# A change to a kernel

A Trainium2 kernel in raw Bass. Each change is traced through the code before it is run; then its result is given, and at the end why.

## The inputs

From the reference program:

~~~python
D_MODEL = 1024
BATCH = 1
SEQ = 1024
DEPTH = 2
DEC_BATCH = 8
DEC_SEQ = 8
PAST_LEN = 8192
PAGE_SIZE = 128
HEAD_DIM = 64
A_WIDTH = D_MODEL // 4
B_WIDTH = D_MODEL // 2
C_WIDTH = D_MODEL - A_WIDTH - B_WIDTH
A_HEADS = A_WIDTH // HEAD_DIM
B_HEADS = B_WIDTH // HEAD_DIM
B_KV_HEADS = B_HEADS // 2
C_HEADS = C_WIDTH // HEAD_DIM
MIX_WIDTH = A_WIDTH + B_WIDTH + C_WIDTH
IDX_HEADS = 8
IDX_DIM = 64
TOPK_MAX = 256
Q_BLOCK = 128
ROT_DIM = HEAD_DIM // 4
ROPE_THETA = 500000.0
MLSTM_CHUNK = 64
DECAY_LORA = 64
AAA_LORA = 64
GATE_LORA = 128
RWKV_LN_EPS = 64e-5
NORM_EPS = 1e-6
D_FF = ((8 * D_MODEL + 767) // 768) * 256
A_SPLITS = (A_WIDTH, A_WIDTH, A_WIDTH, A_WIDTH, 2 * A_HEADS)
B_SPLITS = (B_WIDTH, B_KV_HEADS * HEAD_DIM, B_KV_HEADS * HEAD_DIM,
            IDX_HEADS * IDX_DIM, IDX_DIM, IDX_HEADS)
C_SPLITS = (C_WIDTH, C_WIDTH, C_WIDTH, DECAY_LORA, AAA_LORA, GATE_LORA)
A_PROJ = sum(A_SPLITS)
B_PROJ = sum(B_SPLITS)
C_PROJ = sum(C_SPLITS)
~~~

The reference program's inputs, by name, type and shape:

~~~text
x_prompt: float32 [1, 1024, 1024]
x_sample: float32 [8, 8, 1024]
cache_k: float32 [2, 640, 128, 4, 64]
cache_v: float32 [2, 640, 128, 4, 64]
cache_idx_k: float32 [2, 640, 128, 64]
state_mlstm_C: float32 [2, 8, 4, 64, 64]
state_mlstm_n: float32 [2, 8, 4, 64]
state_mlstm_m: float32 [2, 8, 4]
state_rwkv_shift: float32 [2, 8, 1024]
state_rwkv_S: float32 [2, 8, 4, 64, 64]
page_table: int32 [8, 64]
norm_mix: float32 [2, 1024]
w_in: float32 [2, 1024, 3664]
mlstm_gate_b: float32 [2, 8]
mlstm_norm: float32 [2, 256]
rwkv_mu: float32 [2, 1024]
rwkv_w0: float32 [2, 256]
rwkv_w2: float32 [2, 64, 256]
rwkv_a0: float32 [2, 256]
rwkv_a2: float32 [2, 64, 256]
rwkv_g2: float32 [2, 128, 256]
rwkv_k_k: float32 [2, 256]
rwkv_k_a: float32 [2, 256]
rwkv_r_k: float32 [2, 4, 64]
rwkv_ln_w: float32 [2, 256]
rwkv_ln_b: float32 [2, 256]
w_out: float32 [2, 1024, 1024]
norm_ffn: float32 [2, 1024]
w_gate: float32 [2, 1024, 2816]
w_up: float32 [2, 1024, 2816]
w_down: float32 [2, 2816, 1024]
norm_final: float32 [1024]
~~~

## The kernel

This version passes the check below. Parts that the changes do not touch are left out, as marked.

~~~python
from contextlib import ExitStack
import math
import numpy as np
import concourse.bass as bass
from concourse import mybir
F32 = mybir.dt.float32
U32 = mybir.dt.uint32
I32 = mybir.dt.int32
BF16 = mybir.dt.bfloat16
ALU = mybir.AluOpType
ACT = mybir.ActivationFunctionType
AX = mybir.AxisListType.X
P = 128
D = 1024
KT = D // P
SEQ = 1024
DEPTH = 2
DB = 8
DT = 8
NS = DB * DT
# ... lines 21 to 23 left out
HD = 64
# ... lines 25 to 32 left out
TOPK = 256
PAGE = 128
NPAGES = 64
# ... lines 36 to 61 left out
    def sb(self, name, shape, dt=F32):
        return self.ctx.enter_context(self.nc.sbuf_tensor(name, shape, dt, allow_name_mangling=True))
    def ps(self, name, shape):
        return self.ctx.enter_context(self.nc.psum_tensor(name, shape, F32, allow_name_mangling=True))
    def sem(self, name):
        s = self.nc.alloc_semaphore(name=f"{name}_{self.nc.next_id()}")
        self.sems.append(s)
        return s
# ... lines 70 to 79 left out
    def __init__(self, eng, sem, base=0):
        self.eng, self.sem, self.base, self.n = eng, sem, base, 0
# ... lines 82 to 93 left out
RUN = 4
# ... lines 95 to 106 left out
def stage_front(nc, l, io, sc, const):
# ... lines 108 to 121 left out
    table = io["cache_idx_k"].rearrange("l n (c o) d -> (l n c) (o d)", o=RUN)
    RING = 6
    PIECES = 8
    TURNED = PIECES * DB
    NJ = TURNED + DB
    START, RATE = 10, 4
    ENDED = START + NJ // RATE
# ... lines 129 to 134 stand in the diff
        nT = st.sb("nT", [P, KT, ROWS])
        ws = st.sb("w_small", [P, KT, SMALL])
        wb = [st.sb(f"w_in{b}", [P, KT, 512]) for b in range(2)]
        g = st.sb("g_mix", [P, D])
        xn = [st.sb(f"xn{b}", [P, D]) for b in range(2)]
# ... lines 140 to 149 left out
        pages = st.sb("pages", [P, 2 * DB], I32)
        pf = st.sb("pages_f", [P, 2 * DB])
        lq = st.sb("layer_run", [P, 1])
        idx = st.sb("idx", [P, PIECES, 2 * DB], U32)
        ring = [st.sb(f"ik{n}", [P, 2, RUN, HD]) for n in range(RING)]
        qa = st.sb("iq_all", [P, 2, 4, NS])
        iq = st.sb("iq_diag", [P, DB, 2, IH, DT])
        ikn = st.sb("ik_new", [HD, NS])
# ... lines 158 to 164 stand in the diff
        cand = st.sb("cand", [P, 1], I32)
        keep = st.sb("keep", [P, 1], I32)
        zero = st.sb("zero", [P, 1])
        one = st.sb("one", [P, 1])
        cnt = st.sb("counts", [P, BITS + 1])
        fin = st.sb("above_equal", [P, 2])
        lim = st.sb("limits", [P, 5])
        ends = st.sb("page_ends", [P, NPAGES // 2 + 1])
        pp = [st.ps(f"pp{i}", [P, 512]) for i in range(2)]
        ptx = st.ps("p_turn", [P, 4, P])
        acc = st.ps("p_score", [P, 512])
        pt = [st.ps(f"pt{i}", [P, 4, P]) for i in range(2)]
        pi = [st.ps(f"pi{i}", [P, 512]) for i in range(2)]
        ptot, pfin = acc[:, 0:BITS + 1], acc[:, 64:72]
        ident, masks = const["ident"], const["masks"]
# ... lines 180 to 186 left out
        (pages_l, idx_r, zeroed, i_loaded, iq_r, kt_p, kt_r, i_p, i_r, w_p, placed) = (st.sem(n) for n in (
            "pages_loaded", "idx_ready", "zeroed", "index_loaded", "iq_ready", "kT_psum", "kT_ready", "idx_psum", "relu_ready", "sum_psum", "score_placed"))
        got = [st.sem(f"got{n}") for n in range(RING)]
        (counted, total, fin_c, fin_p, ranked, rank_p, ends_r, table_r, out_stored) = (st.sem(n) for n in (
            "counted", "total", "final_counted", "final_total", "ranked", "rank_total", "ends_ready", "table_ready", "table_stored"))
        with nc.Block() as block:
            @block.sync
            def _(sp):
# ... lines 195 to 233 left out
                def load_index():
# ... lines 235 to 241 left out
                    with nc.allow_non_contiguous_dma(reason="a few words"):
                        for f in range(2):
                            for h in range(IH):
                                r = HD * f + DT * h
                                sp.dma_start(iwc[r:r + DT, 0, :], sc["iw"][S:S + NS, h:h + 1].rearrange("(b t) o -> t (b o)", t=DT)).then_inc(i_loaded, 16)
# ... lines 247 to 252 left out
                def copy_shift():
                    all_stored(last_unit[FIRST_A - 1])
                    sp.dma_start(sc["prev"][0:1, :], io["zeros"][0:1, :]).then_inc(fixed, 16)
                    sp.dma_start(sc["prev"][S:S + NS, :].rearrange("(b t) n -> b t n", t=DT)[:, 0, :], layer(io["state_rwkv_shift"], l)).then_inc(fixed, 16)
                    sp.dma_start(io["p_rwkv_shift"][bass.ds(l, 1)].rearrange("o b n -> (o b) n"), sc["pc"][S - 1:S, :]).then_inc(fixed, 16)
                    sp.dma_start(io["s_rwkv_shift"][bass.ds(l, 1)].rearrange("o b n -> (o b) n"),
                                 sc["pc"][S:S + NS, :].rearrange("(b t) n -> b t n", t=DT)[:, DT - 1, :]).then_inc(fixed, 16)
# ... lines 260 to 289 left out
                sp.dma_start(sc["page_counts"][:, 0:NPAGES // 2 + 1], ends[0:NS, :]).then_inc(out_stored, 16)
                sp.dma_start(sc["page_counts"][:, NPAGES // 2 + 1:], ends[NS:P, 1:]).then_inc(out_stored, 16)
                ranks = sc["ranks"].rearrange("(q f g) k -> f q (g k)", f=2, g=NPAGES // 2)
                sp.wait_ge(table_r, 1)
                for f in range(2):
                    sp.dma_start(ranks[f], eq[f * NS:(f + 1) * NS, 0:HALF]).then_inc(out_stored, 16)
# ... lines 296 to 298 left out
                    sp.wait_ge(t_stored[b], 16 * NTURN // 2)
            @block.gpsimd
            def _(pool):
                pool.memset(iq[:, :, :, :, :], 0.0).then_inc(zeroed, 1)
                pool.memset(pk[:, :], 0.0).then_inc(zeroed, 1)
# ... lines 304 to 310 stand in the diff
                        pool.indirect_dma_start(ring[J % RING][:, f, :, :].rearrange("p o d -> p (o d)"), None, table,
                                                bass.IndirectOffsetOnAxis(ap=idx[:, m, 2 * b + f:2 * b + f + 1], axis=0)).then_inc(got[J % RING], 16)
            @block.tensor
            def _(pe):
                def turn_in(o):
# ... lines 316 to 318 left out
                    for k in range(KT):
                        ins = pe.transpose(pt[k // 4][:, k % 4, :], xn[o % 2][:, k * P:(k + 1) * P], ident[:, :])
# ... lines 321 to 352 left out
                    for j in range(TURNS[c]):
                        ins = pe.transpose(ptx[:, j, :], v[:, j * P:(j + 1) * P], ident[:, :])
                    ins.then_inc(turned, 1)
                def turn(J):
                    pe.wait_ge(got[J % RING], 32 * (J // RING + 1))
# ... lines 358 to 368 stand in the diff
                        pe.wait_ge(kt_r, 2 * J + 2)
                        ins = pe.matmul(pi[J % 2][:, :], iq[:, b, :, :, :].rearrange("p a h t -> p (a h t)"), kt[J % 2][:, :, :], start=True, stop=True)
                    else:
# ... lines 372 to 393 stand in the diff
                    if u == START:
                        pe.wait_ge(nT_ready, 2 * TILES)
                        turn(0)
                        turn(1)
# ... lines 398 to 404 stand in the diff
                        pe.matmul(ptot[:, k:k + 1], pair, cnt[:, k:k + 1], start=True, stop=True).then_inc(total, 1)
                    elif k == BITS + 2:
                        pe.wait_ge(fin_c, 1)
                        pe.matmul(pfin[:, 0:2], pair, fin[:, :], start=True, stop=True)
                        pe.matmul(pfin[:, 2:3], below, fin[:, 1:2], start=True, stop=True).then_inc(fin_p, 1)
# ... lines 410 to 419 left out
            def _(act):
                def square(o):
# ... lines 422 to 426 left out
                    act.activation(stat[:, o, 1:2], stat[:, o, 0:1], ACT.Sqrt, bias=const["eps"][:, 0:1], scale=1.0 / D).then_inc(root, 1)
                def turn_in(o):
                    t = ORDER[o]
                    act.wait_ge(xT_psum, 2 * o + 2)
                    act.activation(nT[:, 4:8, t * P:(t + 1) * P], pt[1][:, :, :], ACT.Copy).then_inc(nT_ready, 1)
                def evict(u):
# ... lines 433 to 438 left out
                    if t == NT and c != IK:
                        act.wait_ge(zeroed, 3)
                        act.activation(pr[u % PR][0:NS, 0:256], pp[u % 2][0:NS, 0:256], ACT.Copy)
                        act.activation(pr[u % PR][0:NS, 256:512], pp[u % 2][NS:P, 0:256], ACT.Copy).then_inc(chunk_out, 1)
                    else:
# ... lines 444 to 461 stand in the diff
                        copy_kt(J + 2)
                def step(u):
                    if 1 <= u < TILES - 1:
                        square(u + 1)
# ... lines 466 to 482 left out
            def _(dve):
# ... lines 484 to 488 left out
                def turn_in(o):
                    t = ORDER[o]
                    dve.wait_ge(xT_psum, 2 * o + 1)
                    dve.tensor_copy(nT[:, 0:4, t * P:(t + 1) * P], pt[0][:, :, :]).then_inc(nT_ready, 1)
# ... lines 493 to 526 left out
                def place_indices():
# ... lines 528 to 531 left out
                    chain(dve.tensor_scalar(lq[:, :], const["lrow"][:, :], 1.0 / RUN, None, ALU.mult))
                    chain(dve.tensor_scalar(pf[:, :], pf[:, :], float(PAGE // RUN), lq[:, 0:1], ALU.mult, ALU.add))
# ... lines 534 to 536 left out
                def lay_queries():
# ... lines 538 to 540 left out
                    for f in range(2):
                        r = slice(HD * f, HD * f + HD)
                        for e in range(2):
                            dve.tensor_copy(iq[r, :, f, :, :].rearrange("p b (j e) t -> p e j b t", e=2)[:, e], qa[r, e, :, :].rearrange("p j (b t) -> p j b t", t=DT))
                        dst = pk[r, :].rearrange("p (b x) -> p b x", x=P + DT)[:, :, f * NS:f * NS + DT]
                        ins = dve.tensor_tensor(dst, masks[r, PICK:PICK + 1, f * DT:(f + 1) * DT].to_broadcast([HD, DB, DT]), iwc[r, 1, :].unsqueeze(2).to_broadcast([HD, DB, DT]), ALU.mult)
                    ins.then_inc(iq_r, 1)
                def copy_kt(J):
# ... lines 549 to 555 stand in the diff
                        dst = s[:, 0:HALF].rearrange("p (g c m o) -> p m o g c", g=32, c=SUB, m=PIECES)[:, m]
                        ins = dve.tensor_copy(dst, acc[:, :].rearrange("p (o g c) -> p o g c", o=RUN, g=32))
                    else:
                        ins = dve.tensor_copy(s[:, HALF:], acc[:, 0:NS])
                    ins.then_inc(placed, 1)
                def piece(J):
                    if J + 2 < TURNED:
                        copy_kt(J + 2)
                    if J and J % DB == 0:
                        place(J // DB - 1)
                def count(k, value):
                    dve.tensor_scalar(hit, s[:, :], value, 0.0, ALU.is_ge, ALU.add, accum_out=cnt[:, k:k + 1]).then_inc(counted, 1)
                def settle(k):
                    dve.wait_ge(total, k + 1)
                    if k == 0:
                        chain(dve.tensor_scalar(thr[:, :], ptot[:, 0:1], TOPK - 0.5, -1.0, ALU.is_lt, ALU.mult))
                    else:
                        chain(dve.scalar_tensor_tensor(out=keep[:, :], in0=ptot[:, k:k + 1], scalar=TOPK - 0.5, in1=bit_f[:, k - 1:k], op0=ALU.is_ge, op1=ALU.mult))
# ... lines 574 to 584 left out
                def write_tables():
# ... lines 586 to 610 left out
                    dve.tensor_scalar(ends[:, 1:], rank[:, 0:HALF].rearrange("p (g k) -> p g k", k=PAGE)[:, :, PAGE - 1], lim[:, 3:4], None, ALU.add).then_inc(ends_r, 1)
# ... lines 612 to 647 left out
def stage_mlstm(nc, l, io, sc, const):
    H1 = HD + 1
    CHAINED = 21
    def group(seqs, W, tiles, row0, tag):
        G, L = seqs, W // seqs
        with Stage(nc) as st:
# ... lines 654 to 704 left out
            with nc.Block() as block:
# ... lines 706 to 718 left out
                def _(dve):
                    dve.memset(v1[:, :, :], 1.0).then_inc(made, 1)
                    dve.tensor_copy(sel[:, :, :], ident[0:AH, 0:AH].unsqueeze(2).to_broadcast([AH, AH, P])).then_inc(made, 1)
# ... lines 722 to 746 left out
            def body(i):
# ... lines 748 to 763 left out
                with nc.Block() as block:
# ... lines 765 to 837 left out
                    def _(act):
                        def tile(t, b_):
# ... lines 840 to 842 left out
                            act.activation(qk[:, :, :], pq[:, :, 0:W], ACT.Copy).then_inc(qk_r, 1)
                            act.activation(og[0:W, 0, :], a[0:W, 3 * AW:4 * AW], ACT.Exp, scale=-1.0).then_inc(og_e, 1)
                            act.wait_ge(absd, at(absd, 1))
                            act.activation(fr[:, 1, :], fr[:, 0, :], ACT.Exp, scale=-1.0).then_inc(exped, 1)
# ... lines 847 to 856 left out
                            act.activation(dn[0:W, 2, :], dn[0:W, 1, :], ACT.Sqrt, bias=const["eps"][0:W, 0:1], scale=1.0 / HD).then_inc(rt_r, 1)
                        each_tile(act, tile)
                    @block.vector
                    def _(dve):
                        def tile(t, b_):
# ... lines 862 to 900 left out
                            dve.tensor_tensor(dg[:, :, :], ident[0:AH, 0:AH].unsqueeze(2).to_broadcast([AH, AH, G]),
                                              dec[:, :].unsqueeze(1).to_broadcast([AH, AH, G]), ALU.mult).then_inc(dd, 1)
# ... lines 903 to 907 left out
                            dve.scalar_tensor_tensor(out=kw[0:W, :, :], in0=a[0:W, AW:2 * AW].rearrange("p (h d) -> p h d", d=HD), scalar=HD ** -0.5,
                                                     in1=col[0:W, 1, :].unsqueeze(2).to_broadcast([W, AH, HD]), op0=ALU.mult, op1=ALU.mult).then_inc(kw_r, 1)
# ... lines 910 to 988 left out
def stage_rwkv(nc, l, io, sc, const):
    CHAINED = 30
    def group(seqs, W, tiles, row0, tag):
# ... lines 992 to 997 left out
        with Stage(nc) as st:
# ... lines 999 to 1092 left out
            def body(i):
# ... lines 1094 to 1110 left out
                with nc.Block() as block:
# ... lines 1112 to 1125 left out
                    def _(act):
                        def tile(t, b):
# ... lines 1128 to 1134 left out
                            act.activation(lT[:, :, :], bk[0][:, 0:2 * W].rearrange("p (a t) -> p a t", a=2), ACT.Copy).then_inc(lora_T, 1)
                            act.wait_ge(lora_o, at(lora_o, 2))
                            act.activation(gg[0:W, :], bk[2][0:W, 0:CW], ACT.Copy).then_inc(g_out, 1)
# ... lines 1138 to 1147 left out
                            for n, b_ in enumerate((5, 6, 7, 0)):
                                act.wait_ge(tT_p, at(tT_p, n + 1))
                                act.activation(tT[:, n, :, :], hw(bk[b_], HD), ACT.Copy).then_inc(tT_r, 1)
                            act.wait_ge(var_r, at(var_r, 1))
                            act.activation(sm[0:W, 5, :], sm[0:W, 4, :], ACT.Sqrt, bias=const["lneps"][0:W, 0:1], scale=1.0 / HD).then_inc(std_r, 1)
# ... lines 1153 to 1397 left out
    at = [0] * len(costs)
# ... lines 1399 to 1411 left out
def rwkv_strand(nc, st, l, io, sc, const, bk):
# ... lines 1413 to 1454 left out
    ident, masks = const["ident"], const["masks"]
# ... lines 1456 to 1482 left out
        one = lambda n: layer(io[n], l)[0, :] if len(io[n].shape) == 2 else layer(io[n], l).rearrange("a b -> (a b)")
# ... lines 1484 to 1509 left out
    def scalar(act):
        for t in range(NT):
# ... lines 1512 to 1519 left out
            act.activation(lT[:, :, :], bk[0][:, 0:2 * W].rearrange("p (a t) -> p a t", a=2), ACT.Copy).then_inc(lora_T, 1)
# ... lines 1521 to 1524 left out
            act.activation(gg[:, :], bk[2][:, 0:CW], ACT.Copy).then_inc(g_out, 1)
# ... lines 1526 to 1536 left out
            for n, b_ in enumerate((1, 2, 3, 0)):
                act.wait_ge(tT_p, at(tT_p, n + 1))
                act.activation(tT[:, n, :, :], hw(bk[b_], HD), ACT.Copy).then_inc(tT_r, 1)
# ... lines 1540 to 1543 left out
            for j in range(1, levels):
                act.wait_ge(Y_p, at(Y_p, j))
                act.activation(Y[:, :, :], hw(bk[2]), ACT.Copy).then_inc(Y_r, 1)
# ... lines 1547 to 1549 left out
            act.activation(U[:, :, :], hv(bk[1]), ACT.Copy).then_inc(U_r, 1)
            act.wait_ge(W_p, at(W_p, 1))
            act.activation(GT[:, :, :], hw(bk[3], HD), ACT.Copy).then_inc(W_r, 1)
            yield
            act.wait_ge(W_p, at(W_p, 2))
            act.activation(Wv[:, :, :], hv(bk[2]), ACT.Copy).then_inc(W_r, 1)
# ... lines 1556 to 1559 left out
            act.activation(y[:, :, :], hv(bk[0]), ACT.Copy).then_inc(y0_r, 1)
# ... lines 1561 to 1563 left out
            act.activation(sm[:, 5, :], sm[:, 4, :], ACT.Sqrt, bias=const["lneps"][:, 0:1], scale=1.0 / HD).then_inc(std_r, 1)
# ... lines 1565 to 1783 left out
def dsa_strand(nc, st, l, io, sc, const, bk):
# ... lines 1785 to 1790 left out
    ALL = sum(width(i) for i in TOPPED)
# ... lines 1792 to 1806 left out
    rl = [st.sb(f"relu{b}", [P, SEQ]) for b in range(2)]
    acc = st.sb("score", [P, ALL])
# ... lines 1809 to 1814 left out
    one = st.sb("one", [P, 1])
    bit = st.sb("bit", [P, BITS], I32)
    bit_f = st.sb("bit_value", [P, BITS])
    sums = st.sb("sign_sums", [P, NACT])
# ... lines 1819 to 1828 left out
    ident, masks = const["ident"], const["masks"]
    po, pt = bk[3], bk[2]
# ... lines 1831 to 1922 left out
    def scalar(act):
        def relu(n):
# ... lines 1925 to 1927 left out
            for m, (c0, cw) in enumerate(seen(i)):
                g = chunk0[n] + m
                act.wait_ge(idx_p, g + 1)
                act.activation(rl[n % 2][:, c0:c0 + cw], bk[g % 4][:, 0:cw], ACT.Relu, scale=HD ** -0.5).then_inc(idx_r, 1)
        def sign(k):
            n, i = NDVE + k, TOPPED[NDVE + k]
            act.activation(rank[:, off[i]:off[i] + width(i)], acc[:, off[i]:off[i] + width(i)], ACT.Sign, bias=cand[:, n:n + 1].bitcast(F32), scale=-1.0, accum_out=sums[:, k:k + 1]).then_inc(signed, 1)
        def expo(H):
# ... lines 1936 to 1939 left out
            act.activation(pr[H % 2][:, 0:width(i)], s[H % 2][:, 0:width(i)], ACT.Exp, bias=mx[i % 2][:, 2, h:h + 1], scale=HD ** -0.5, accum_out=mx[i % 2][:, 3, h:h + 1]).then_inc(p_r, 1)
        def turned(H, m):
# ... lines 1942 to 1947 left out
            act.activation(pT[H % 2][:, c0:c0 + cw], pt[:, 0:cw], ACT.Copy).then_inc(pt_r, 1)
# ... lines 1949 to 1971 left out
    def vector(dve):
        chain = Chain(dve, chain_s)
        part = lambda t, i: t[:, off[i]:off[i] + width(i)]
        def weigh(n):
            i, h = IDX[n]
            a, w = part(acc, i), iw[:, 1, i, h:h + 1]
            dve.wait_ge(idx_r, chunk0[n + 1])
            if h == 0:
                ins = dve.tensor_scalar(a, rl[n % 2][:, 0:width(i)], w, None, ALU.mult)
            else:
                ins = dve.scalar_tensor_tensor(out=a, in0=rl[n % 2][:, 0:width(i)], scalar=w, in1=a, op0=ALU.mult, op1=ALU.add)
            ins.then_inc(idx_used, 1)
            dve.wait_ge(idx_used, n + 1)
            if h == IH - 1:
                last = acc[:, off[i] + i * P:off[i] + width(i)]
                chain(dve.tensor_tensor(last, last, masks[:, CAUSAL_QK, :], ALU.add))
# ... lines 1988 to 2015 left out
        def pick(n, k):
# ... lines 2017 to 2044 left out
        def finish(i):
# ... lines 2046 to 2049 left out
            dve.tensor_tensor(o[i % 2][:, :, :], po[:, :].rearrange("p (h d) -> p h d", d=HD), mx[i % 2][:, 4, :].unsqueeze(2).to_broadcast([P, BH, HD]), ALU.mult).then_inc(o_r, 1)
# ... lines 2051 to 2127 left out
GQ = 16
QGROUPS = NS // GQ
NSLOT = 2 + TOPK
PAGE_PART = 32
def attend_strand(nc, st, l, io, sc, const, bk):
    table = io["cache_kv"].rearrange("l n s w -> (l n s) w")
    KW = KVH * HD
    R = GQ * BH
    NKEY = TOPK + NS
    LANES = 4
    W = R // LANES
    STEP = W + BH
    PER = GQ // LANES
    UNITS = 2 * QGROUPS
    UQ = GQ // 2
    BATCHES = PER // 2
    RING = 18
    LAG = 15
# ... lines 2146 to 2158 stand in the diff
    k_idx = st.sb("kv_idx", [P, NS, 2], U32)
    kv = [st.sb(f"kv_sel{n}", [P, 2, 2 * KW]) for n in range(RING)]
    qs = st.sb("q_all", [P, 4, NS])
    kn = st.sb("k_new", [P, 2, NS])
    vn = st.sb("v_new", [NS, KW])
    qd = st.sb("q_diag", [P, 2, GQ * STEP])
    qf = st.sb("q_rows", [P, 2, R])
    pd = st.sb("p_diag", [P, 2, GQ * STEP])
    pn = st.sb("p_new", [NS, R])
    kt = [st.sb(f"kT{b}", [P, 2, TOPK]) for b in range(2 * LANES)]
    bias = st.sb("bias", [P, NKEY])
    held = st.sb("held", [P, 1])
    S = [st.sb(f"S{b}", [P, NKEY]) for b in range(2)]
# ... lines 2172 to 2175 left out
    pt = [bk[b][:, :].rearrange("p (a n) -> p a n", a=2) for b in range(2)]
    pS = bk[2]
    pP = bk[3][:, 0:3 * P].rearrange("p (a n) -> p a n", a=3)
    pb = bk[3][:, 3 * P:3 * P + NS + 1]
    pO = bk[4][0:R, 0:KW].rearrange("r (k d) -> r k d", k=KVH)
    p_found = bk[5][:, 0:2 * (PAGE + 2)].rearrange("p (f k) -> p f k", f=2)
    ident, masks = const["ident"], const["masks"]
    (loaded, t_loaded, zeroed, turned_c, parted, pick_r, found_p, found_u, k_ready, bias_p, biased, q_r, kt_p, kt_r, qk, mx_r, e_r, pT_p, pd_r, v_used, o_p, y_r, chain_s) = (st.sem(n) for n in (
# ... lines 2184 to 2189 stand in the diff
    JOBS = NS + LAG - LANES + 2
    probs_at = {UQ * (u + 1) + LANES + 2: u for u in range(UNITS)}
    out_at = {UQ * (u + 1) - LANES + LAG: u for u in range(UNITS)}
# ... lines 2193 to 2203 stand in the diff
        yield
        for n in range(GQ):
            yield
        for j in range(JOBS):
            if j - 1 in out_at:
                u = out_at[j - 1]
                sp.wait_ge(y_r, u + 1)
                for n in range(UQ * u, UQ * (u + 1)):
                    row = SEQ + token(n)
                    q = token(n) % GQ
# ... lines 2214 to 2217 left out
    def gpsimd(pool):
        for n in range(NS):
            if n % LANES == 0:
                pool.wait_ge(k_ready, n // LANES + 1)
            if n >= RING:
                pool.wait_ge(v_used, (n - RING) // LANES + 1)
            for f in range(2):
                pool.indirect_dma_start(kv[n % RING][:, f, :], None, table,
                                        bass.IndirectOffsetOnAxis(ap=k_idx[:, token(n), f:f + 1], axis=0)).then_inc(got[n % RING], 16)
# ... lines 2227 to 2236 stand in the diff
            if n >= 2:
                pe.wait_ge(kt_r, n - 1)
            for f in range(2):
                for a in range(2):
                    ins = pe.transpose(pt[n % 2][:, a, f * P:(f + 1) * P], kv[n % RING][:, f, a * P:(a + 1) * P], ident[:, :])
            ins.then_inc(kt_p, 1)
        def begin(g):
# ... lines 2244 to 2247 left out
            for a in range(2):
                pe.matmul(pS[:, TOPK:NKEY], qf[:, a, :], kn[:, a, :], start=(a == 0), stop=(a == 1))
        def score(m):
            u, g, i = m // BATCHES, m // PER, m % PER
# ... lines 2252 to 2255 left out
            pe.wait_ge(kt_r, (m + 1) * LANES)
            for a in range(2):
                for c in range(LANES):
                    ins = pe.matmul(pS[c * W:(c + 1) * W, 0:TOPK], n_q(qd, c, i)[:, a, :], kt[m % 2 * LANES + c][:, a, :], start=(m % BATCHES == 0 and a == 0), stop=(m % BATCHES == BATCHES - 1 and a == 1))
            ins.then_inc(qk, 1)
        def turn_probs(u):
            pe.wait_ge(e_r, u + 1)
            pe.wait_ge(biased, min((u + 1) // 2 + 1, QGROUPS))
            for f in range(2):
                pe.transpose(pP[:, f, :], S[u % 2][:, f * P:(f + 1) * P], ident[:, :])
            pe.transpose(pP[0:NS, 2, :], S[u % 2][:, TOPK:NKEY], ident[:, :]).then_inc(pT_p, 1)
        def value(m):
            u, i = m // BATCHES, m % PER
# ... lines 2269 to 2271 left out
                if u:
                    pe.wait_ge(y_r, u)
            for f in range(2):
                for c in range(LANES):
                    ins = pe.matmul(bk[4][c * W:(c + 1) * W, 0:KW], n_q(pd, c, i)[:, f, :], kv[(m * LANES + c) % RING][:, f, KW:2 * KW], start=(m % BATCHES == 0 and f == 0), stop=False)
# ... lines 2277 to 2285 stand in the diff
        for n in range(GQ):
            find(n)
            yield
        pe.wait_ge(loaded, 48)
        for j in range(JOBS):
            if j < NS:
                turn(j)
            if j % LANES == 0 and 1 <= j <= NS:
                score(j // LANES - 1)
            if j + GQ < NS:
                find(j + GQ)
            if (j - LAG) % LANES == 0 and 0 <= j - LAG < NS:
                value((j - LAG) // LANES)
# ... lines 2299 to 2301 left out
    def scalar(act):
        def turn_in(n):
            act.wait_ge(kt_p, n + 1)
            if n >= 2 * LANES:
                act.wait_ge(qk, n // LANES - 1)
            act.activation(kt[n % (2 * LANES)][:, :, :], pt[n % 2], ACT.Copy).then_inc(kt_r, 1)
        def exps(u):
            act.wait_ge(mx_r, u + 1)
            act.activation(S[u % 2][:, :], S[u % 2][:, :], ACT.Exp, bias=mx[u % 2][:, 1:2], scale=HD ** -0.5, accum_out=mx[u % 2][:, 2:3]).then_inc(e_r, 1)
        yield
        for n in range(GQ):
            yield
        for j in range(JOBS):
            if j < NS:
                turn_in(j)
            if j % UQ == 1 and 1 <= j // UQ <= UNITS:
                exps(j // UQ - 1)
            yield
# ... lines 2320 to 2339 stand in the diff
                chain(dve.tensor_scalar(seen[:, :], p_found[:, f, 0:PAGE], r1_col[:, f:f + 1], 0.0, ALU.is_lt, ALU.add, accum_out=off[:, token(n), f:f + 1]))
            dve.tensor_copy(phys[:, :, token(n), :], p_found[:, :, PAGE:PAGE + 2].rearrange("p f m -> p m f")).then_inc(found_u, 1)
        def place_rows(b):
            first = token(b * LANES)
            q = slice(first, first + GQ - PER + 1, PER)
            dve.wait_ge(found_u, (b + 1) * LANES)
            chain(dve.tensor_tensor(phys[:, 0, q, :], phys[:, 0, q, :], phys[:, 1, q, :], ALU.add))
            chain(dve.scalar_tensor_tensor(out=phys[:, 0, q, :], in0=phys[:, 0, q, :], scalar=float(PAGE), in1=off[:, q, :], op0=ALU.mult, op1=ALU.add))
            dve.tensor_scalar(k_idx[:, q, :], phys[:, 0, q, :], const["lrow"][:, 0:1], None, ALU.add).then_inc(k_ready, 1)
        def find_rows(n):
            find_offsets(n)
            if n + 2 < NS:
                pick_pages(n + 2)
            if n % LANES == LANES - 1:
                place_rows(n // LANES)
        def place_queries(g):
            if g:
                dve.wait_ge(qk, g * PER)
            for e in range(2):
                r = slice(HD * e, HD * e + HD)
                for a in range(2):
                    src = qs[r, 2 * a:2 * a + 2, g * GQ:(g + 1) * GQ].rearrange("p j q -> p q j")
# ... lines 2362 to 2365 left out
        def mask_slots(g):
            dve.wait_ge(bias_p, g + 1)
            chain(dve.tensor_copy(held[:, :], pb[:, NS:NS + 1]))
            dve.tensor_copy(bias[:, TOPK:NKEY], pb[:, 0:NS]).then_inc(biased, 1)
            chain(dve.tensor_scalar(bias[:, 0:TOPK], slot_row, held[:, 0:1], NEG, ALU.is_ge, ALU.mult))
# ... lines 2371 to 2378 left out
        def place_probs(u):
# ... lines 2380 to 2383 left out
            dve.tensor_copy(pn[:, :], pP[0:NS, 2, :]).then_inc(pd_r, 1)
# ... lines 2385 to 2422 left out
def mlstm_strand(nc, st, l, io, sc, const, bk):
# ... lines 2424 to 2448 left out
    S = st.sb("m_scores", [P, AH, W])
# ... lines 2450 to 2460 left out
    A, B = bk
# ... lines 2462 to 2465 left out
    pk = B[0:HD, :].rearrange("p (a t) -> p a t", a=AH)
# ... lines 2467 to 2471 left out
    ident, masks, ones = const["ident"], const["masks"], const["ones"]
# ... lines 2473 to 2576 left out
    def scalar(act):
        for t in range(NT):
# ... lines 2579 to 2581 left out
            act.activation(qk[:, AH:2 * AH, :], pk, ACT.Copy).then_inc(k_r, 1)
            act.wait_ge(y_r, t)
            act.activation(og[:, 0, :], a[:, 3 * AW:4 * AW], ACT.Exp, scale=-1.0).then_inc(og_e, 1)
# ... lines 2585 to 2587 left out
            act.activation(fr[:, 1, :], fr[:, 0, :], ACT.Exp, scale=-1.0).then_inc(exped, 1)
# ... lines 2589 to 2592 left out
            act.activation(qk[:, 0:AH, :], pq, ACT.Copy).then_inc(q_r, 1)
# ... lines 2594 to 2607 left out
            act.activation(dn[:, 2, :], dn[:, 1, :], ACT.Sqrt, bias=const["eps"][:, 0:1], scale=1.0 / HD).then_inc(rt_r, 1)
# ... lines 2609 to 2611 left out
    def vector(dve):
# ... lines 2613 to 2617 left out
        for t in range(NT):
# ... lines 2619 to 2649 left out
            dve.tensor_tensor(ub[:, :, :], u[:, :].unsqueeze(1).to_broadcast([AH, AH, W]), ident[0:AH, 0:AH].unsqueeze(2).to_broadcast([AH, AH, W]), ALU.mult).then_inc(ub_r, 1)
# ... lines 2651 to 2658 left out
            dve.scalar_tensor_tensor(out=kw[:, :, :], in0=a[:, AW:2 * AW].rearrange("p (h d) -> p h d", d=HD), scalar=HD ** -0.5,
                                     in1=col[:, 1, :].unsqueeze(2).to_broadcast([P, AH, HD]), op0=ALU.mult, op1=ALU.mult).then_inc(kw_r, 1)
# ... lines 2661 to 2669 left out
            dve.tensor_tensor(t1[:, :, :], pI, col[:, 2, :].unsqueeze(2).to_broadcast([P, AH, H1]), ALU.mult).then_inc(t1_r, 1)
# ... lines 2671 to 2730 left out
def stage_mix_out(nc, l, io, sc, const, nT):
    with Stage(nc) as st:
# ... lines 2733 to 2741 left out
        pt = [st.ps(f"pt{i}", [P, 4, P]) for i in range(4)]
# ... lines 2743 to 2745 left out
        with nc.Block() as block:
# ... lines 2747 to 2801 left out
            def _(act):
                def turn_in(t):
# ... lines 2804 to 2806 left out
                    act.activation(yT[t % 2][:, 4:8, :], pt[1][:, :, :], ACT.Copy).then_inc(yT_ready, 1)
                def norm(t):
# ... lines 2809 to 2811 left out
                    act.activation(stat[:, t, 1:2], stat[:, t, 0:1], ACT.Sqrt, bias=const["eps"][:, 0:1], scale=1.0 / D).then_inc(root, 1)
                def turn_out(t):
                    act.wait_ge(nT_psum, 2 * t + 2)
                    act.activation(nT[:, 4:8, t * P:(t + 1) * P], pt[3][:, :, :], ACT.Copy).then_inc(nT_ready, 1)
# ... lines 2816 to 2825 left out
            def _(dve):
                chain = Chain(dve, chain_s)
                def turn_in(t):
# ... lines 2829 to 2831 left out
                    dve.tensor_copy(yT[t % 2][:, 0:4, :], pt[0][:, :, :]).then_inc(yT_ready, 1)
# ... lines 2833 to 2848 left out
                def turn_out(t):
                    dve.wait_ge(nT_psum, 2 * t + 1)
                    dve.tensor_copy(nT[:, 0:4, t * P:(t + 1) * P], pt[2][:, :, :]).then_inc(nT_ready, 1)
# ... lines 2852 to 2865 left out
def ffn_up(nc, l, io, sc, const, nT, w_down, wd_loaded):
    NC = len(FF_COLS)
    with Stage(nc) as st:
# ... lines 2869 to 2879 left out
        with nc.Block() as block:
# ... lines 2881 to 2913 left out
            def _(act):
                with act.Fori(0, FT - 1, 2) as f:
                    for m in range(2 * NC):
# ... lines 2917 to 2919 left out
                        act.activation(e[m % 2][:, 0:cw], pg[m % NC][:, 0:cw], ACT.Exp, scale=-1.0).then_inc(exped, 1)
                        act.activation(gate[m % 2][:, 0:cw], pg[m % NC][:, 0:cw], ACT.Copy).then_inc(gate_out, 1)
# ... lines 2922 to 3016 left out
def stage_final(nc, io, sc, const):
    with Stage(nc) as st:
# ... lines 3019 to 3024 left out
        with nc.Block() as block:
# ... lines 3026 to 3036 left out
            def _(act):
# ... lines 3038 to 3041 left out
                act.activation(stat[:, 1, :], stat[:, 0, :], ACT.Sqrt, bias=const["eps"][:, 0:1], scale=1.0 / D).then_inc(root, 1)
# ... lines 3043 to 3061 left out
def stage_start(nc, io, sc, const):
    with Stage(nc) as st:
        filled = st.sem("filled")
        laid = st.sem("laid")
        with nc.Block() as block:
            @block.vector
            def _(dve):
# ... lines 3069 to 3071 left out
                dve.memset(const["lrow"][:, :], -float(io["cache_kv"].shape[1] * PAGE)).then_inc(filled, 1)
# ... lines 3073 to 3084 left out
    sc = {}
# ... lines 3086 to 3091 left out
        sc[name] = nc.dram_tensor("scratch_" + name, shape, F32).ap()
    for name, rows in (("qT", slice(0, 4)), ("kT", slice(4, 6)), ("iqT", slice(6, 10))):
        sc[name] = sc["turned"][rows]
# ... lines 3095 to 3127 left out
        same = (s // c == t // c)
# ... lines 3129 to 3169 left out
    arrays, io = {}, {}
# ... lines 3171 to 3186 left out
        io[name] = nc.dram_tensor("in_" + name, a.shape, mybir.dt.from_np(a.dtype), kind="ExternalInput").ap()
    for name, shape in OUTPUTS:
        io[name] = nc.dram_tensor("out_" + name, shape, F32, kind="ExternalOutput").ap()
# ... lines 3190 to 3192 left out
~~~

## The check

Each version is built for the chip and then run in the instruction-level simulator with its race detector on. The run must end, and the outputs must be finite and agree with the reference within bounds. A version can fail by a data race, a semaphore race, a deadlock, NaN or inf, wrong values, a read of memory that it has not written, or a refusal by the build. The simulator fills memory that was never written with NaN and refuses most reads of bytes that still belong to an earlier tile. The race detector takes semaphore waits and drains, with what follows from them, as order. Queue order serves between TensorE's matmuls and transposes, except in the row-tile case below; on another engine it does not order a compute instruction's write after an earlier compute instruction's read, whatever the distance. It also counts as data races, when nothing orders them, two engines on one PSUM bank and 32-partition quadrant, reads included; two matmuls from different row tiles of one tiling mode into one bank and quadrant; and two Pool instructions in which different Q7 cores both read or both write the same 16 partitions, the cores being counted from each operand's start partition. A wait on an engine's compute instruction covers its earlier compute instructions. Most reads of SBUF or PSUM bytes last written under another tensor's name are refused, padding included.

## Change 1, to the kernel above

~~~diff
--- before.py
+++ after.py
@@ -129,6 +129,8 @@
     COUNT0 = ENDED + 1
     BITS = 31
     N = HALF + NS
+    def seq_of(J):
+        return J % 2 * (DB // 2) + J % DB // 2
     def pieces(u):
         return range(RATE * (u - START), RATE * (u - START + 1)) if START <= u < ENDED else ()
     with Stage(nc) as st:
@@ -158,7 +160,7 @@
         iwc = st.sb("iw_cols", [P, 2, DB])
         pk = st.sb("pick", [P, DB * (P + DT)])
         kt = [st.sb(f"ikT{b}", [P, 4, P]) for b in range(2)]
-        rl = [st.sb(f"relu{b}", [P, 512]) for b in range(2)]
+        rl = [st.sb(f"relu{b}", [P, 512]) for b in range(4)]
         bit = st.sb("bit", [P, BITS], I32)
         bit_f = st.sb("bit_value", [P, BITS])
         thr = st.sb("thr", [P, 1], I32)
@@ -304,7 +306,7 @@
                 pool.memset(pr[1][:, :], 0.0).then_inc(zeroed, 1)
                 pool.wait_ge(idx_r, 1)
                 for J in range(TURNED):
-                    m, b = J // DB, J % DB
+                    m, b = J // DB, seq_of(J)
                     if J >= RING:
                         pool.wait_ge(kt_p, J - RING + 1)
                     for f in range(2):
@@ -358,11 +360,11 @@
                     if J:
                         pe.wait_ge(kt_r, 2 * J)
                     for f in range(2):
-                        for o in range(RUN):
-                            ins = pe.transpose(pt[f][0:HD, o, :], ring[J % RING][:, f, o, :], ident[:, :])
+                        for a in range(RUN // 2):
+                            ins = pe.transpose(pt[f][:, a, :], ring[J % RING][:, f, 2 * a:2 * a + 2, :].rearrange("p e d -> p (e d)"), ident[:, :])
                     ins.then_inc(kt_p, 1)
                 def score(J):
-                    b = J % DB
+                    b = seq_of(J)
                     if J >= 2:
                         pe.wait_ge(i_r, J - 1)
                     if J < TURNED:
@@ -372,22 +374,27 @@
                         ins = pe.matmul(pi[J % 2][0:HD, 0:NS], iq[0:HD, b, 0, :, :].rearrange("p h t -> p (h t)"), ikn[:, :], start=True, stop=True)
                     ins.then_inc(i_p, 1)
                 def weigh(J):
-                    m, b = J // DB, J % DB
-                    pe.wait_ge(i_r, J + 1)
-                    if b == 0 and m:
+                    m = J // DB
+                    pe.wait_ge(i_r, J + 2)
+                    if J % DB == 0 and m:
                         pe.wait_ge(placed, m)
-                    w = pk[:, b * P:(b + 1) * P]
                     if m < PIECES:
-                        ins = pe.matmul(acc[:, :], w, rl[J % 2][:, :], start=(b == 0), stop=(b == DB - 1))
+                        for f in range(2):
+                            for k in range(2):
+                                b = seq_of(J + k)
+                                r = f * NS + b // (DB // 2) * 32
+                                ins = pe.matmul(acc[r:r + 32, :], pk[:, b * P + r:b * P + r + 32], rl[(J + k) % 4][:, :], start=(J % DB == 0), stop=(J % DB == DB - 2))
                     else:
-                        ins = pe.matmul(acc[:, 0:NS], w[0:HD, :], rl[J % 2][0:HD, 0:NS], start=(b == 0), stop=(b == DB - 1))
-                    ins.then_inc(w_p, 1)
+                        for k in range(2):
+                            b = seq_of(J + k)
+                            ins = pe.matmul(acc[:, 0:NS], pk[0:HD, b * P:(b + 1) * P], rl[(J + k) % 4][0:HD, 0:NS], start=(J % DB + k == 0), stop=(J % DB + k == DB - 1))
+                    ins.then_inc(w_p, 2)
                 def piece(J):
                     score(J)
                     if J + 2 < TURNED:
                         turn(J + 2)
-                    if J:
-                        weigh(J - 1)
+                    if J and J % 2 == 0:
+                        weigh(J - 2)
                 def step(u):
                     if 2 <= u < TILES:
                         turn_in(u)
@@ -398,7 +405,7 @@
                         pe.wait_ge(iq_r, 1)
                     unit(u)
                     if u == ENDED:
-                        weigh(NJ - 1)
+                        weigh(NJ - 2)
                     k = u - COUNT0 - 1
                     if 0 <= k <= BITS:
                         pe.wait_ge(counted, k + 1)
@@ -444,18 +451,20 @@
                         act.activation(pr[u % PR][:, 0:cw], pp[u % 2][:, 0:cw], ACT.Copy).then_inc(chunk_out, 1)
                 def relu(J):
                     act.wait_ge(i_p, J + 1)
-                    if J >= 2:
-                        act.wait_ge(w_p, J - 1)
+                    if J >= 4:
+                        act.wait_ge(w_p, J // 2 * 2 - 2)
                     if J < TURNED:
-                        ins = act.activation(rl[J % 2][:, :], pi[J % 2][:, :], ACT.Relu, scale=HD ** -0.5)
+                        ins = act.activation(rl[J % 4][:, :], pi[J % 2][:, :], ACT.Relu, scale=HD ** -0.5)
                     else:
-                        ins = act.activation(rl[J % 2][0:HD, 0:NS], pi[J % 2][0:HD, 0:NS], ACT.Relu, scale=HD ** -0.5)
+                        ins = act.activation(rl[J % 4][0:HD, 0:NS], pi[J % 2][0:HD, 0:NS], ACT.Relu, scale=HD ** -0.5)
                     ins.then_inc(i_r, 1)
                 def copy_kt(J):
                     act.wait_ge(kt_p, J + 1)
                     if J >= 2:
                         act.wait_ge(i_p, J - 1)
-                    act.activation(kt[J % 2][HD:P, :, :], pt[1][0:HD, :, :], ACT.Copy).then_inc(kt_r, 1)
+                    runs = kt[J % 2][HD:P, :, :].rearrange("p (a e) n -> p e a n", e=2)
+                    act.activation(runs[:, 0], pt[1][0:HD, 0:RUN // 2, :], ACT.Copy)
+                    act.activation(runs[:, 1], pt[1][HD:P, 0:RUN // 2, :], ACT.Copy).then_inc(kt_r, 1)
                 def piece(J):
                     relu(J)
                     if J + 2 < TURNED:
@@ -549,7 +558,9 @@
                     dve.wait_ge(kt_p, J + 1)
                     if J >= 2:
                         dve.wait_ge(i_p, J - 1)
-                    dve.tensor_copy(kt[J % 2][0:HD, :, :], pt[0][0:HD, :, :]).then_inc(kt_r, 1)
+                    runs = kt[J % 2][0:HD, :, :].rearrange("p (a e) n -> p e a n", e=2)
+                    dve.tensor_copy(runs[:, 0], pt[0][0:HD, 0:RUN // 2, :])
+                    dve.tensor_copy(runs[:, 1], pt[0][HD:P, 0:RUN // 2, :]).then_inc(kt_r, 1)
                 def place(m):
                     dve.wait_ge(w_p, DB * (m + 1))
                     if m < PIECES:
@@ -2146,13 +2157,14 @@
     slots = const["slots"]
     r1_col = slots[:, 0:2]
     slot_row = slots[:, 2:2 + TOPK]
-    rk = st.sb("page_ranks", [NPAGES, NS, PAGE + 2])
-    cn = st.sb("page_counts", [NS, NPAGES + 1])
-    cT = st.sb("counts_by_page", [NPAGES, 2, NS])
-    pg_i = st.sb("page_i", [NPAGES, DB], I32)
-    part_i = st.sb("page_parts_i", [NPAGES, 2, DB], I32)
-    past = [st.sb(f"past{b}", [NPAGES, TOPK]) for b in range(2)]
-    pick = [st.sb(f"page_of_slot{b}", [NPAGES, TOPK]) for b in range(2)]
+    rk = st.sb("page_ranks", [P, NS, PAGE + 2])
+    cn = st.sb("page_counts", [NS, 2, 2, NPAGES])
+    cT = st.sb("counts_by_page", [P, 2, NS])
+    pg_i = st.sb("page_i", [P, DB], I32)
+    part_i = st.sb("page_parts_i", [P, 2, DB], I32)
+    half_slots = st.sb("half_slots", [P, P])
+    past = [st.sb(f"past{b}", [P, P]) for b in range(2)]
+    pick = [st.sb(f"page_of_slot{b}", [P, P]) for b in range(2)]
     seen = st.sb("seen", [P, PAGE])
     off = st.sb("slot_offset", [P, NS, 2])
     phys = st.sb("slot_page", [P, 2, NS, 2])
@@ -2184,6 +2196,8 @@
         "at_loaded", "table_loaded", "at_zeroed", "counts_turned", "parted", "pick_ready", "found_psum", "found_used", "kv_idx_ready", "bias_psum", "bias_ready", "q_ready", "kT_psum", "kT_ready", "k_used",
         "mx_ready", "exp_ready", "pT_psum", "p_diag_ready", "v_used", "o_psum", "at_y_ready", "at_dve_chain"))
     got = [st.sem(f"got_kv{n}") for n in range(RING)]
+    ranks_in = [st.sem(f"ranks_loaded{g}") for g in range(QGROUPS)]
+    halves = [slice(f * NPAGES, (f + 1) * NPAGES) for f in range(2)]
     stored = [st.sem(f"at_stored{b}") for b in range(2)]
     n_q = lambda t, lane, i: t[:, :, lane * PER * STEP + i * W:lane * PER * STEP + (i + 1) * W]
     diag = lambda t: t[:, :, :].rearrange("p a (q x) -> p a q x", x=STEP)
@@ -2193,11 +2207,15 @@
     def token(n):
         return n // GQ * GQ + n % LANES * PER + n % GQ // LANES
     def sync(sp):
-        sp.dma_start(cn[:, :], sc["page_counts"]).then_inc(t_loaded, 16)
-        sp.dma_start(pg_i[:, :], io["page_cols"]).then_inc(t_loaded, 16)
         for n in range(2):
-            h = NS // 2
-            sp.dma_start(rk[:, n * h:(n + 1) * h, 0:PAGE], sc["ranks"].rearrange("(q g) k -> g q k", g=NPAGES)[:, n * h:(n + 1) * h, :]).then_inc(t_loaded, 16)
+            for f in range(2):
+                sp.dma_start(cn[:, n, f, :], sc["page_counts"][:, n:n + NPAGES]).then_inc(t_loaded, 16)
+        for f in range(2):
+            sp.dma_start(pg_i[halves[f], :], io["page_cols"]).then_inc(t_loaded, 16)
+        for g in range(QGROUPS):
+            q = slice(g * GQ, (g + 1) * GQ)
+            for f in range(2):
+                sp.dma_start(rk[halves[f], q, 0:PAGE], sc["ranks"].rearrange("(q g) k -> g q k", g=NPAGES)[:, q, :]).then_inc(ranks_in[g], 16)
         sp.dma_start(kn[:, :, :], sc["kT"][:, :, SEQ:SEQ + NS].rearrange("a p n -> p a n")).then_inc(loaded, 16)
         sp.dma_start(qs[:, :, :], sc["qT"][:, :, SEQ:SEQ + NS].rearrange("a p n -> p a n")).then_inc(loaded, 16)
         sp.dma_start(vn[:, :], sc["v"][SEQ:SEQ + NS, :]).then_inc(loaded, 16)
@@ -2227,10 +2245,12 @@
     def tensor(pe):
         def find(n):
             pe.wait_ge(pick_r, n + 1)
+            if n % GQ == 0:
+                pe.wait_ge(ranks_in[n // GQ], 32)
             if n:
                 pe.wait_ge(found_u, n)
             for f in range(2):
-                ins = pe.matmul(p_found[:, f, :], pick[n % 2][:, f * P:(f + 1) * P], rk[:, token(n), :], start=True, stop=True)
+                ins = pe.matmul(p_found[:, f, :], pick[n % 2][halves[f], :], rk[halves[f], token(n), :], start=True, stop=True)
             ins.then_inc(found_p, 1)
         def turn(n):
             pe.wait_ge(got[n % RING], 32 * (n // RING + 1))
@@ -2277,9 +2297,9 @@
             ins.then_inc(v_used, 1)
             if m % BATCHES == BATCHES - 1:
                 pe.matmul(out, pn[:, :], vn[:, :], start=False, stop=True).then_inc(o_p, 1)
-        pe.wait_ge(t_loaded, 64)
+        pe.wait_ge(t_loaded, 96)
         for n in range(2):
-            ins = pe.transpose(pP[0:NPAGES, n, 0:NS], cn[:, n:n + NPAGES], ident[0:NS, 0:NS])
+            ins = pe.transpose(pP[:, n, 0:NS], cn[:, n, :, :].rearrange("q f g -> q (f g)"), ident[0:NS, 0:NS])
         ins.then_inc(turned_c, 1)
         yield
         pe.wait_ge(parted, 1)
@@ -2320,20 +2340,22 @@
     def vector(dve):
         chain = Chain(dve, chain_s)
         def page_parts():
-            dve.wait_ge(t_loaded, 64)
+            for f in range(2):
+                dve.tensor_copy(half_slots[halves[f], :], slot_row[halves[f], f * P:(f + 1) * P])
+            dve.wait_ge(t_loaded, 96)
             dve.tensor_scalar(part_i[:, 0, :], pg_i[:, :], -PAGE_PART, None, ALU.bitwise_and)
             chain(dve.tensor_scalar(part_i[:, 1, :], pg_i[:, :], PAGE_PART - 1, None, ALU.bitwise_and))
             for n in range(2):
                 for b in range(DB):
-                    dve.tensor_copy(rk[:, b * DT:(b + 1) * DT, PAGE + n], part_i[:, n, b:b + 1].to_broadcast([NPAGES, DT]))
+                    dve.tensor_copy(rk[:, b * DT:(b + 1) * DT, PAGE + n], part_i[:, n, b:b + 1].to_broadcast([P, DT]))
             dve.wait_ge(turned_c, 1)
-            dve.tensor_copy(cT[:, :, :], pP[0:NPAGES, 0:2, 0:NS]).then_inc(parted, 1)
+            dve.tensor_copy(cT[:, :, :], pP[:, 0:2, 0:NS]).then_inc(parted, 1)
             dve.wait_ge(parted, 1)
         def pick_pages(n):
             if n >= 2:
                 dve.wait_ge(found_p, n - 1)
-            chain(dve.tensor_scalar(past[n % 2][:, :], slot_row[0:NPAGES, :], cT[:, 0, token(n):token(n) + 1], None, ALU.is_ge))
-            dve.scalar_tensor_tensor(out=pick[n % 2][:, :], in0=slot_row[0:NPAGES, :], scalar=cT[:, 1, token(n):token(n) + 1], in1=past[n % 2][:, :], op0=ALU.is_lt, op1=ALU.mult).then_inc(pick_r, 1)
+            chain(dve.tensor_scalar(past[n % 2][:, :], half_slots[:, :], cT[:, 0, token(n):token(n) + 1], None, ALU.is_ge))
+            dve.scalar_tensor_tensor(out=pick[n % 2][:, :], in0=half_slots[:, :], scalar=cT[:, 1, token(n):token(n) + 1], in1=past[n % 2][:, :], op0=ALU.is_lt, op1=ALU.mult).then_inc(pick_r, 1)
         def find_offsets(n):
             dve.wait_ge(found_p, n + 1)
             for f in range(2):
~~~

### Trace

1. The diff, hunk by hunk.
 - Front, `seq_of(J)`: maps a job to a sequence.
 - `rl`: 2 buffers become 4, of [P, 512].
 - Pool loop: the `idx` column is now chosen by `seq_of(J)`.
 - PE `turn`: two [P,128] transposes per `pt[f]` replace four [P,64] ones. `score` takes `b = seq_of(J)`.
 - PE `weigh`: one call per pair of jobs, on 32-row outputs of `acc`, with `w_p` raised by 2. `piece` calls it on even J, and `ENDED` calls `weigh(NJ - 2)`.
 - ACT `relu`: indexes `rl` modulo 4 and has a new `w_p` threshold. `copy_kt` becomes two copies on ACT and two on DVE.
 - Attend buffers: `rk`, `cT`, `pg_i`, `part_i` reach 128 partitions, `cn` is [NS,2,2,64], `half_slots` is new, and `past`/`pick` are [P,P].
 - New semaphores `ranks_in[g]`, and slices `halves` = 0:64 and 64:128.
 - `sync`: four `cn` loads, two `pg_i` loads, and eight rank loads.
 - PE `find`: operands from `halves[f]`, with a wait on `ranks_in`.
 - Turning of the counts: `t_loaded` 96, full-height output.
 - DVE `page_parts` and `pick_pages`: all 128 partitions.

2. `seq_of`: J=0..7 gives 0,4,1,5,2,6,3,7, and J=64..71 the same. This is a permutation of 0..7. The Pool's `idx[:, m, 2*b+f]`, `iq[:, b]` and `pk` all use it, so the sequence is consistent.

3. Turn and copy. Transposing `ring[:, f, 2a:2a+2, :]` puts (e,d) on the partitions, so row 64e+d of `pt[f][:, a, :]` is run 2a+e. `runs[:, e]` takes `kt` blocks e and 2+e as [64,2,128], from `pt[..][e half, 0:2, :]`. Shapes agree. Can PE overwrite `pt` between the two copies? `turn(J)` waits `kt_r` at 2J, and each engine's increment sits on its second copy, which covers the first. One engine cannot be ahead in that count, because its copy J needs `kt_p` J+1, which comes from that very turn. Closed.

4. `weigh` columns. In `pk`, block b starts at b*136 + f*64, which is offset 8b + f*64 in the window at b*128. For b=3, f=1 that is 88..95, and r=64 covers 64..95. For b=7, f=1 it is 120..127, with r=96. Neighbouring blocks stay outside: b=7's predecessor ends below the window. Every other column was a zero contribution before, so dropping it loses nothing. The k=0 jobs have b in 0..3 (quadrants 0 and 2) and the k=1 jobs b in 4..7 (quadrants 1 and 3).

5. Flags. At J%8==0 each of the four quadrants gets its first matmul with `start=True`, once. The Trainium skill states that the clear covers bank × written quadrants, so no quadrant clears another's sums. The matmuls contract over all 128 rows, so they share one row tile. The m=8 branch starts only at J+k=64 and stops at 71. All its operands start at partition 0, and `placed` 8 comes before it.

6. Counts. `weigh(0)` in piece 2 waits `i_r` 2 and makes `w_p` 2. `relu(4)` and `relu(5)` wait 2, `relu(6)` waits 4, and `relu(8)` waits 6, given by `weigh(4)` in PE piece 6. Buffers 0 and 1 are free by then. `weigh(6)` in piece 8 makes `w_p` 8, which `place(0)` in DVE piece 8 needs. `weigh(8)` in piece 10 waits `placed` 1. Middle: `weigh(62)` in piece 64 makes 64 for `place(7)`, and `weigh(64)` in piece 66 waits `placed` 8. Last: `weigh(70)` at u=28 makes 72 = 8*9. No cycle appears. An increment of 2 on a matmul is unusual: the skill's overview says compute semaphores step by 1, though nothing printed shows the build refusing 2. It stays a small risk.

7. Space. The front grows by 4 KiB per partition, and its total cannot be formed from the printed lines. Attend grows 764 + 512 bytes and loses 2048.

8. Attend loads. `t_loaded` receives 4 + 2 increments of 16, which is 96, and both waiters ask 96. Each `ranks_in[g]` gets 32. `find(n)` waits it at n = 0, 16, 32, 48, and `token(n)` stays inside n//16's group. `sc["page_counts"][:, n:n+64]` with n=1 ends at column 65, the table's width. Fine.

9. `half_slots` is written by DVE before `t_loaded`, and first read in `pick_pages`. `dve.wait_ge(parted, 1)` waits on the later `cT` copy, and a wait on an engine's compute instruction covers its earlier compute instructions. Half f holds slots 128f..128f+127. The transpose of `cn` as [64,128] yields `cT` rows 64f+g, the count for page g in both halves. Values are right, and `pick` [halves[f]] gives the same product as the old column slice. The `rk` columns 128 and 129 are written by DVE over all 128 partitions, while the DMAs write 0:128 only. No overlap.

10. `find`, run for n=0. f=0: `pick[0][0:64, :]` against `rk[0:64, token, :]`, K=64 at row position 0, writes `p_found[:, 0, :]`. f=1: `pick[0][64:128, :]` against `rk[64:128, ...]`, K=64 at row position 64, writes `p_found[:, 1, :]`. Are the outputs in separate banks? `p_found = bk[5][:, 0:2 * (PAGE + 2)]` is 260 fp32, 1040 bytes: f=0 takes bytes 0..519 and f=1 520..1039, on all 128 partitions. With `bk[5]` a 2 KiB bank tile like the others, both land in the same bank and all four quadrants.

11. Does anything order the two? The waits on `pick_r`, `ranks_in` and `found_u` all precede the f loop. Inside it stands only `ins = pe.matmul(...)`, and the sole increment `found_p` comes after the second. Queue order is enough for TensorE writes except across row tiles. The skill's PSUM page says different row tiles of one tiling mode may not write one bank × quadrant together, and that such a pair raises a collision. Before the change both operands started at partition 0, one row tile, so queue order served. Now the row tiles are 0 and 64 of the same 64-row mode. The disjoint columns do not help. This follows to a failure, at n=0 and at every later n.

12. Neighbours: `find(n)` against `find(n-1)` is closed by `found_u`, through DVE's reads. The transposes of `cn` start at partition 0 for both n. Nothing there adds a second fault.

13. Weighing. The front rewrite holds up in index, flag and count. The remaining risks there are the step of 2 and 4 KiB of space, neither shown to fail. The collision in `find` is present on every schedule, since no wait lies between its two matmuls. The forecast is a data race reported on the bank of `p_found`, the first time attend looks up pages.

Verdict before the run: it fails with a data race (chance of passing: 6 in 100).

### Result

The version failed with a data race.

~~~text
PsumBankConflict: PSUM bank conflict (core 0): PE WRITE(bank5_4986) and the earlier PE WRITE(bank5_4986) both use PSUM bank 5, partitions 0-31, and nothing orders them: the earlier instruction is PE instruction #1327 and engine PE is only synchronized with PE instructions through #1324. PSUM collision: two Tensor Engine matmuls from different row tiles (stationary operands at SBUF partitions 0 and 64, tiling mode 64x128) write the same PSUM bank quadrant (partitions 0-127 and 0-127) without ordering. The PE array runs different row tiles of one tiling mode concurrently; on trn2 this is NRT error 1004 (PSUM_COLLISION) at 4 or more fp32 columns per matmul and silently wrong sums at 1-2 columns.
Prior Instruction I-6173 :  PE Matmult wait:S[ranks_loaded0_5087]>=32 out=[dt.float32@bank5_4986_set:[[512, 128], [1, 130]]] in=[dt.float32@page_ranks_4989_set:[[8320, 64], [1, 130]], dt.float32@page_of_slot0_4997_set:[[128, 64], [1, 128]]] start_tensor_calc=True stop_tensor_calc=True tile_size=(64, 128) tile_position=(0, 0) 
Current Instruction I-6174 :  PE Matmult out=[dt.float32@bank5_4986_set+130:[[512, 128], [1, 130]]] in=[dt.float32@page_ranks_4989_set+532480:[[8320, 64], [1, 130]], dt.float32@page_of_slot0_4997_set+8192:[[128, 64], [1, 128]]] start_tensor_calc=True stop_tensor_calc=True tile_size=(64, 128) tile_position=(64, 0)  update:S[found_psum_5052]++1
~~~

## Trying a fix

Steps 10 and 11 found this fault. I-6173 and I-6174 are the f=0 and f=1 matmuls of `find(0)`, at row tiles 0 and 64 of mode 64x128, in bank 5. One repair is to make the second wait for the first's completion.

~~~diff
--- before.py
+++ after.py
@@ -2198,4 +2198,5 @@
     got = [st.sem(f"got_kv{n}") for n in range(RING)]
     ranks_in = [st.sem(f"ranks_loaded{g}") for g in range(QGROUPS)]
+    half_found = st.sem("half_found")
     halves = [slice(f * NPAGES, (f + 1) * NPAGES) for f in range(2)]
     stored = [st.sem(f"at_stored{b}") for b in range(2)]
@@ -2251,4 +2252,7 @@
                 pe.wait_ge(found_u, n)
             for f in range(2):
+                if f:
+                    ins.then_inc(half_found, 1)
+                    pe.wait_ge(half_found, n + 1)
                 ins = pe.matmul(p_found[:, f, :], pick[n % 2][halves[f], :], rk[halves[f], token(n), :], start=True, stop=True)
             ins.then_inc(found_p, 1)
~~~

The f=0 matmul now raises `half_found` on completion, and f=1 waits for n + 1, so the two row tiles never write bank 5 together. The next `find` is already held by `found_u`. The awaited matmul stands earlier in the same queue, so no cycle arises. The f=1 clear touches bits, not the f=0 data. One more semaphore is taken. A value fault or a later race in attend, hidden so far, is the larger risk, and a modest one. Chance of passing: 88 in 100.

The patched version passed the check.

The run confirms the repair in the simulator; the patched version was not run on a chip. The patch cures the fault: the f=1 matmul starts only once the f=0 matmul has completed. It gives up the overlap of the two matmuls within each `find(n)` and takes one more semaphore, but keeps the split of the slots over both partition halves. Giving both matmuls of one call operands at one start partition would be another place to mend it.

## Why change 1 failed

The rule is on the Trainium skill's PSUM page: TensorE queue order does not separate two matmuls from different row tiles of one tiling mode that write one bank and quadrant, and disjoint columns do not help. Before the change both operands of both matmuls started at partition 0, so queue order served. A chip would be harmed: the page gives error 1004 at 4 or more fp32 columns per matmul, and 130 are written here.

The trace in hindsight. The forecast was right, and steps 10 and 11 decided it. Step 10 took `bk[5]` to be one 2 KiB bank without its declaration; the message confirms it with a partition stride of 512 fp32. Step 6 left open whether `then_inc(w_p, 2)` is accepted, and step 7 whether the front's 4 KiB of growth fits. The failing run had already been built and had reached `find(0)` in attend, and the patched version passed with both unchanged, so build and simulator accept them.

To carry over. When a change moves a matmul's operands to another start partition, check whether any matmul from another row tile of the same tiling mode writes the same PSUM bank and quadrant, and whether a semaphore wait that covers the earlier one or an explicit drain, not queue order, stands between them.
